# A change to a kernel

A Trainium2 kernel in raw Bass. Each change is traced through the code before it is run; then its result is given, and at the end why.

## The inputs

From the reference program:

~~~python
D_MODEL = 1024
BATCH = 1
SEQ = 1024
DEPTH = 2
DEC_BATCH = 8
DEC_SEQ = 16
PAST_LEN = 512
CHUNK = 64
N_A_LAYERS = DEPTH // 2
N_B_LAYERS = DEPTH - N_A_LAYERS
A_HEADS = 8
A_DQK = D_MODEL // 16
A_DV = D_MODEL // A_HEADS
A_QK_WIDTH = A_HEADS * A_DQK
A_V_WIDTH = A_HEADS * A_DV
A_IN_WIDTH = 2 * A_QK_WIDTH + 2 * A_V_WIDTH + 2 * A_HEADS
GATE_CAP = 15.0
B_HEADS = 16
B_HD = D_MODEL // B_HEADS
Q_BLOCK = 128
KVF_WIDTH = 2 * D_MODEL + B_HEADS
D_FF = ((8 * D_MODEL // 3 + 255) // 256) * 256
EPS = 1e-6
kernel_name = "yoco_mlstm_fox_stream_step"
_drawn_inputs = setup_inputs
def setup_inputs(seed: int = 0) -> dict:
    key = jax.random.key(seed)
    ks = jax.random.split(key, 24)
    f32 = jnp.float32
    def nrm(k, shape, scale=1.0):
        return scale * jax.random.normal(k, shape, f32)
    def w(k, shape, fan_in):
        return jax.random.normal(k, shape, f32) * fan_in ** -0.5
    def gain(k, shape):
        return 1.0 + 0.05 * jax.random.normal(k, shape, f32)
    return dict(
        x_prompt=nrm(ks[0], (BATCH, SEQ, D_MODEL)),
        x_sample=nrm(ks[1], (DEC_BATCH, DEC_SEQ, D_MODEL)),
        cache_k=nrm(ks[2], (DEC_BATCH, PAST_LEN, B_HEADS, B_HD)),
        cache_v=nrm(ks[3], (DEC_BATCH, PAST_LEN, B_HEADS, B_HD)),
        cache_logf=jax.nn.log_sigmoid(jax.random.uniform(ks[4], (DEC_BATCH, PAST_LEN, B_HEADS), f32, 1.0, 4.0)),
        state_c=nrm(ks[5], (DEC_BATCH, N_A_LAYERS, A_HEADS, A_DV, A_DQK), 0.3),
        state_n=nrm(ks[6], (DEC_BATCH, N_A_LAYERS, A_HEADS, A_DQK), 0.3),
        state_m=jax.random.uniform(ks[7], (DEC_BATCH, N_A_LAYERS, A_HEADS), f32, -1.0, 1.0),
        g_mix=gain(ks[8], (DEPTH, D_MODEL)),
        g_ffn=gain(ks[9], (DEPTH, D_MODEL)),
        w_in_a=w(ks[10], (N_A_LAYERS, D_MODEL, A_IN_WIDTH), D_MODEL),
        b_i_a=nrm(ks[11], (N_A_LAYERS, A_HEADS), 0.1),
        b_f_a=jax.random.uniform(ks[12], (N_A_LAYERS, A_HEADS), f32, 3.0, 6.0),
        g_head_a=gain(ks[13], (N_A_LAYERS, A_V_WIDTH)),
        w_out_a=w(ks[14], (N_A_LAYERS, A_V_WIDTH, D_MODEL), A_V_WIDTH),
        g_kv=gain(ks[15], (D_MODEL,)),
        w_kvf=w(ks[16], (D_MODEL, KVF_WIDTH), D_MODEL),
        b_f_b=jax.random.uniform(ks[17], (B_HEADS,), f32, 1.0, 4.0),
        g_k=gain(ks[18], (B_HD,)),
        w_qg_b=w(ks[19], (N_B_LAYERS, D_MODEL, 2 * D_MODEL), D_MODEL),
        g_q_b=gain(ks[20], (N_B_LAYERS, B_HD)),
        w_o_b=w(ks[21], (N_B_LAYERS, D_MODEL, D_MODEL), D_MODEL),
        w_gu=w(ks[22], (DEPTH, D_MODEL, 2 * D_FF), D_MODEL),
        w_down=w(ks[23], (DEPTH, D_FF, D_MODEL), D_FF),
    )
def setup_inputs(seed=0):
    import zlib
    import numpy as np
    out = dict(_drawn_inputs(seed))
    spreads = {}
    factors = {'cache_logf': 4.176, 'g_q_b': 8.0}
    for name, (base, spread) in spreads.items():
        noise = np.random.default_rng([zlib.crc32(name.encode()), seed]).standard_normal(out[name].shape)
        drawn = base * np.exp(spread * noise) if base else spread * noise
        out[name] = __import__('jax').numpy.asarray(drawn.astype(out[name].dtype))
    for name, factor in factors.items():
        out[name] = (out[name] * factor).astype(out[name].dtype)
    return out
~~~

## The kernel

This version passes the check below. Parts that the changes do not touch are left out, as marked.

~~~python
import concourse.bass as bass
from concourse import mybir
from contextlib import ExitStack, contextmanager
fp32 = mybir.dt.float32
fp32r = mybir.dt.float32r
ACT = mybir.ActivationFunctionType
ALU = mybir.AluOpType
AX = mybir.AxisListType
P = 128
D = 1024
SEQ = 1024
DEC_BATCH, DEC_SEQ, PAST = 8, 16, 512
# ... lines 13 to 782 left out
def mlstm(nc, g, qkvo, h_d, running, c_out, n_out, state_c=None, state_n=None):
# ... lines 784 to 787 left out
    with Scope(nc, tag) as s:
# ... lines 789 to 832 left out
        def exists(i):
            return not isinstance(i, int) or 0 <= i < N_C
# ... lines 835 to 838 left out
        with nc.Block() as block:
# ... lines 840 to 894 left out
            def _(pe):
# ... lines 896 to 981 left out
                def chunk(i, slot):
                    for j in range(A_PAIRS):
                        if j and exists(i + 1):
                            turn(i + 1, 1 - slot, j - 1)
                        ni, nslot, nj = ahead(i, slot, j, 2)
                        if exists(ni):
                            bias(ni, nslot, nj)
                        ni, nslot, nj = ahead(i, slot, j, 1)
                        if exists(ni):
# ... lines 991 to 1021 left out
            def _(act):
# ... lines 1023 to 1045 left out
                def chunk(i, slot):
                    for j in range(A_PAIRS):
                        u = i * A_PAIRS + j
                        if j and exists(i + 1):
                            copy_turned(i + 1, 1 - slot, j - 1)
                        ni, _, nj = ahead(i, slot, j, 2)
                        if exists(ni):
# ... lines 1053 to 1061 left out
                        if j == A_PAIRS - 1 and exists(i - 1):
# ... lines 1063 to 1079 left out
            def _(dve):
# ... lines 1081 to 1115 left out
                def chunk(i, slot):
                    for j in range(A_PAIRS):
                        u = i * A_PAIRS + j
                        if j == 1:
                            if exists(i - 1):
                                finish(i - 1, 1 - slot)
                            if exists(i + 1):
                                token_factors(i + 1, 1 - slot)
                        ni, nslot, nj = ahead(i, slot, j, 2)
                        if exists(ni):
                            argument(ni, nslot, nj)
                        ni, nslot, nj = ahead(i, slot, j, 1)
                        if exists(ni):
# ... lines 1129 to 1170 left out
        loaded, filled, made, own_made, abs_done, exp_done, sum_done, ln_done, lf_done, out_turned, out_copied, turned, copied, cum_done, stored, chain_sem, wide_made = (
            s.sem(n) for n in ("loaded", "filled", "made", "own_made", "abs", "exp", "sum", "ln", "lf_done", "out_turned", "out_copied",
                               "turned", "copied", "cum_done", "stored", "chain", "wide"))
        banks = [s.ps(f"turn{i}", [P, CB]) for i in range(2)]
        outp = s.ps("outp", [P, NT, B_H])
        with nc.Block() as block:
            @block.sync
            def _(sp):
                sp.dma_start(lf[:, :], gates_d).then_inc(loaded, 16)
                sp.dma_start(bias[:, :], b_f.rearrange("(h o) -> h o", o=1)).then_inc(loaded, 16)
                for k in range(DEC_BATCH):
                    sp.dma_start(cached[:, k], cache_logf[k].rearrange("(t p) h -> p t h", p=P)).then_inc(loaded, 16)
                sp.wait_ge(cum_done, 1)
                sp.dma_start(ncp_d, ncp[:, :]).then_inc(stored, 16)
                sp.wait_ge(out_copied, 1)
                sp.dma_start(logf_prompt[0].rearrange("(t p) h -> p t h", p=P), out[:, 0:NP, :]).then_inc(g.late_stored, 16)
                sp.dma_start(logf_sample.rearrange("s t h -> (s t) h"), out[:, NP, :]).then_inc(g.late_stored, 16)
                for k in range(DEC_BATCH):
                    sp.wait_ge(cum_done, 2 + k)
                    sp.dma_start(ncd_d[k], ncd[:, k:k + 1, :].to_broadcast((B_H, DEC_SEQ, DK))).then_inc(g.late_stored, 16)
                sp.wait_ge(stored, 16)
            @block.gpsimd
            def _(pool):
                pool.memset(ones[:, :], 1.0).then_inc(filled, 1)
                pool.memset(g.own[:, :], 1.0).then_inc(filled, 1)
                pool.memset(wide[:, :, :], 0.0).then_inc(filled, 1)
                pool.wait_ge(filled, 3)
                pool.affine_select(out=g.own[:, :], in_=g.own[:, :], compare_op=ALU.is_ge, fill=0.0,
                                   base=0, pattern=[[-DEC_SEQ, DEC_BATCH]], channel_multiplier=1).then_inc(own_made, 1)
                pool.wait_ge(own_made, 1)
                pool.affine_select(out=g.own[:, :], in_=g.own[:, :], compare_op=ALU.is_ge, fill=0.0,
                                   base=DEC_SEQ - 1, pattern=[[DEC_SEQ, DEC_BATCH]], channel_multiplier=-1).then_inc(own_made, 1)
                pool.affine_select(out=wide[:, :, :], in_=wide[:, :, :], compare_op=ALU.is_ge, fill=NEG,
                                   base=0, pattern=[[-DEC_SEQ, DEC_BATCH], [-1, DEC_SEQ]], channel_multiplier=1).then_inc(made, 1)
            @block.scalar
            def _(act):
                log_sigmoid_act(act, u[:, :], (w[:, :], lw[:, :]), (abs_done, 1), exp_done, (sum_done, 1), ln_done)
                for k in range(DEC_BATCH):
                    act.wait_ge(turned, k + 1)
                    act.activation(lall[:, k, 0:PAST], banks[k % 2][0:B_H, :], ACT.Copy).then_inc(copied, 1)
            @block.vector
            def _(dve):
                c = Chain(dve, chain_sem)
                dve.wait_ge(loaded, 16 * (2 + DEC_BATCH))
                c.link(dve.tensor_scalar(lf[:, :], lf[:, :], bias[:, :], None, ALU.add))
                log_sigmoid_dve(dve, c, lf[:, :], u[:, :], w[:, :], lw[:, :], abs_done, exp_done, sum_done, ln_done)
                dve.sem_inc(lf_done, 1)
                dve.wait_ge(filled, 3)
                dve.tensor_tensor_scan(ncp[:, :], ones[:, 0:SEQ], lf[:, 0:SEQ], 0.0, ALU.mult, ALU.subtract).then_inc(cum_done, 1)
                c.link(dve.tensor_copy(lall[:, :, PAST:DK], lf[:, SEQ:T_ALL].rearrange("h (s t) -> h s t", t=DEC_SEQ)))
                for k in range(DEC_BATCH):
                    dve.wait_ge(copied, k + 1)
                    dve.tensor_tensor_scan(ncd[:, k, :], ones[:, 0:DK], lall[:, k, :], 0.0, ALU.mult, ALU.subtract).then_inc(cum_done, 1)
                dve.wait_ge(out_turned, 1)
                dve.tensor_copy(out[:, :, :], outp[:, :, :]).then_inc(out_copied, 1)
                dve.wait_ge(own_made, 2)
                dve.wait_ge(made, 1)
                c.link(dve.tensor_reduce(g.parity[:, :], g.own[:, :].rearrange("p (c e) -> p e c", e=2), axis=AX.X, op=ALU.add))
                c.link(dve.tensor_tensor(wide[:, :, :], wide[:, :, :], spread(g.own[:, :], DEC_SEQ), ALU.mult))
                c.link(dve.tensor_reduce(g.mask_new[:, :], wide[:, :, :].rearrange("p c k -> p k c"), axis=AX.X, op=ALU.add))
            @block.tensor
            def _(pe):
                pe.wait_ge(loaded, 16 * (2 + DEC_BATCH))
                for k in range(DEC_BATCH):
                    if k >= 2:
                        pe.wait_ge(copied, k - 1)
                    for t in range(PAST_T):
                        ins = pe.transpose(banks[k % 2][0:B_H, t * P:(t + 1) * P], cached[:, k, t, :], g.ident[:, :])
                    ins.then_inc(turned, 1)
                pe.wait_ge(lf_done, 1)
                for t in range(NT):
                    ins = pe.transpose(outp[:, t, :], lf[:, t * P:(t + 1) * P], g.ident[0:B_H, 0:B_H])
                ins.then_inc(out_turned, 1)
def fox_prompt(nc, g, q_d, k_prompt, v_prompt, ncp_d, o_d, cache_k):
    UNITS = 2 * NP
    CPP = P
    SLOTS = 2
    AHEAD, PROBS = 2, 4
    kv = k_prompt.rearrange("(t p) d -> p t d", p=P)
    vv = v_prompt.rearrange("(t p) d -> p t d", p=P)
# ... lines 1251 to 1257 stand in the diff
        for u in range(UNITS):
            if with_incoming and FIRST_IN <= u < FIRST_IN + len(IN):
                at, freed_at[0] = at + 1, freed_at[0] + 1
                incoming[u] = (IN[u - FIRST_IN], at, freed_at[0])
                bank = 0
            groups[u] = []
            for a in range(0, u // 2 + 1, 4):
                bank = 1 - bank
                at, freed_at[bank] = at + 1, freed_at[bank] + 1
                groups[u].append((bank, range(a, min(a + 4, u // 2 + 1)), at, freed_at[bank]))
        return groups, incoming, at, freed_at
    every, incoming, PER_PAIR, FREED = layout(True)
    final = layout(False)[0]
    last_in, last_in_freed = incoming[FIRST_IN + len(IN) - 1][1:]
    def groups(j, u):
        return (final if not exists(j + 1) else every)[u]
    def exists(j):
        return not isinstance(j, int) or 0 <= j < B_PAIRS
    def turned_count(j, n):
        return len(IN) + j * PER_PAIR + n
    def freed_count(j, bank, n):
        return (len(IN) if bank == 0 else 0) + j * FREED[bank] + n
    with Scope(nc, "fprompt") as s:
        kq = s.sb("kq", [P, 2, NP, CPP])
        twice = s.sb("twice", [P, 2, NP * 2, 2, B_HD])
        v, ncum = s.sb("v", [P, SLOTS, NP, CPP]), s.sb("ncum", [P, SLOTS, 2, SEQ])
        kk, kl = s.sb("kk", [P, SLOTS, 2, SEQ], fp32r), s.sb("kl", [P, SLOTS, 2, SEQ], fp32r)
        qq = s.sb("qq", [P, SLOTS, 2, SEQ], fp32r)
        ident_r, mask_r = s.sb("ident_r", [P, P], fp32r), s.sb("mask_r", [P, P], fp32r)
        prob, pt = s.sb("prob", [P, PROBS, SEQ]), s.sb("pt", [P, 2, NP, P])
        mx, rs, rinv = s.sb("mx", [P, PROBS]), s.sb("rs", [P, PROBS]), s.sb("rinv", [P, 2])
        o = s.sb("o", [P, SLOTS, NP, CPP])
        (k_loaded, q_loaded, turned, in_high, scores_ready, shifted, max_done, exp_done, pv_ready, o_done, chain_sem, made) = (
            s.sem(n) for n in ("k_loaded", "q_loaded", "turned", "in_high", "scores_ready", "shifted", "max_done",
                               "exp_done", "pv_ready", "o_done", "chain", "made"))
        doubled = s.sem("doubled")
        freed = [s.sem("freed_by_dve"), s.sem("freed_by_act")]
        nc_loaded, v_loaded, stored = ([s.sem(f"{n}{i}") for i in range(SLOTS)] for n in ("nc_loaded", "v_loaded", "stored"))
        settled = s.sem("settled")
        ps = [s.ps(f"scores{e}", [P, SEQ]) for e in range(2)]
        tb = [s.ps(f"turn{i}", [P, 4, P]) for i in range(2)]
        po = [s.ps(f"o_psum{e}", [P, B_HD]) for e in range(2)]
        def pairs(engine, body, chain=None):
            run(engine, B_PAIRS // SLOTS, lambda i: [body(SLOTS * i + slot, slot) for slot in range(SLOTS)],
                chain, peel_last=True, per=SLOTS * UNITS)
        def ahead(j, slot, u):
            return (j, slot, u + AHEAD) if u + AHEAD < UNITS else (j + 1, 1 - slot, u + AHEAD - UNITS)
        def before(j, slot, u):
            return (j, slot, u - 1) if u else (j - 1, 1 - slot, UNITS - 1)
        def copy_probs(engine, copy, bank, j, u):
            for b, tiles, n, _ in groups(j, u):
                if b != bank:
                    continue
                engine.wait_ge(turned, turned_count(j, n))
                if u >= 2 or not below(j, 1):
                    engine.wait_ge(pv_ready, j * UNITS + u - 1)
                copy(pt[:, u % 2, tiles[0]:tiles[-1] + 1, :], tb[bank][:, 0:len(tiles), :]).then_inc(freed[bank], 1)
        with nc.Block() as block:
            @block.sync
            def _(sp):
                def load_kq(j):
                    cols = bass.ds(j * CPP, CPP)
                    sp.dma_start(kq[:, 0], kv[:, :, cols]).then_inc(k_loaded, 16)
                    sp.dma_start(kq[:, 1], qv[:, :, cols]).then_inc(q_loaded, 16)
                def load(j, slot):
                    cols = bass.ds(j * CPP, CPP)
                    if exists(j + 1):
                        wait(sp, doubled, 4 * j + 4)
                        load_kq(j + 1)
                    if not below(j, SLOTS):
                        wait(sp, shifted, (j - 1) * UNITS)
                    for e in range(2):
                        sp.dma_start(ncum[:, slot, e, :], ncp_d[bass.ds(2 * j + e, 1), :].to_broadcast((P, SEQ))).then_inc(nc_loaded[slot], 16)
                    if not below(j, SLOTS):
                        wait(sp, pv_ready, (j - 1) * UNITS)
                    sp.dma_start(v[:, slot], vv[:, :, cols]).then_inc(v_loaded[slot], 16)
                load_kq(0)
                pairs(sp, load)
                for slot in range(SLOTS):
                    sp.wait_ge(v_loaded[slot], 16 * (B_PAIRS // SLOTS))
            @block.gpsimd
            def _(pool):
                def double(j):
                    if not below(j, 1):
                        wait(pool, turned, len(IN) if below(j, 2) else turned_count(j - 2, last_in))
                    for part in range(2):
                        wait(pool, (k_loaded, q_loaded)[part], j * 16 + 16)
                        src = kq[:, part].rearrange("p t (e d) -> p (t e) d", d=B_HD)
                        for r in range(2):
# ... lines 1347 to 1357 stand in the diff
            @block.tensor
            def _(pe):
                def turn_in(j, slot, item, bank_count):
                    part, e, h = item
                    pe.wait_ge(doubled, 4 * j + 2 * part + 2)
                    if bank_count is not None:
                        pe.wait_ge(freed[0], bank_count)
                    for m in range(4):
                        both = twice[:, part, 2 * (4 * h + m) + e].rearrange("p r d -> p (r d)")
                        ins = pe.transpose(tb[0][:, m, :], both, g.ident[:, :])
                    ins.then_inc(turned, 1)
                def scores(j, slot, u):
                    i, e = u // 2, u % 2
                    if u >= 2 or not below(j, 1):
                        pe.wait_ge(shifted, j * UNITS + u - 1)
                    if u == 0:
                        pe.wait_ge(freed[0], len(IN) if below(j, 1) else freed_count(j - 1, 0, last_in_freed))
                    qs, width = slice(i * P, (i + 1) * P), (i + 1) * P
                    for a in range(0, width, CB):
                        b = min(a + CB, width)
                        pe.matmul(ps[e][:, a:b], qq[:, slot, e, qs], kk[:, slot, e, a:b], start=True, stop=False)
                        pe.matmul(ps[e][:, a:b], qq[0:B_HD, slot, e, qs], kl[0:B_HD, slot, e, a:b], start=False, stop=(b < width))
                    pe.matmul(ps[e][:, width - P:width], ident_r[:, :], mask_r[:, :], start=False, stop=True).then_inc(scores_ready, 1)
                def turn(j, u):
                    pe.wait_ge(exp_done, j * UNITS + u + 1)
                    for bank, tiles, n, freed_n in groups(j, u):
                        if freed_n > 1 or bank == 0 or not below(j, 1):
                            pe.wait_ge(freed[bank], freed_count(j, bank, freed_n - 1))
                        for m, t in enumerate(tiles):
                            ins = pe.transpose(tb[bank][:, m, :], prob[:, u % PROBS, t * P:(t + 1) * P], g.ident[:, :])
                        ins.then_inc(turned, 1)
                def weigh(j, slot, u):
                    i, e = u // 2, u % 2
                    for bank, tiles, n, freed_n in groups(j, u):
                        pe.wait_ge(freed[bank], freed_count(j, bank, freed_n))
                    if u >= 2 or not below(j, 1):
                        pe.wait_ge(o_done, j * UNITS + u - 1)
                    if u == 0:
                        pe.wait_ge(v_loaded[slot], (j - slot) * 8 + 16)
                    for t in range(i + 1):
                        ins = pe.matmul(po[e][:, :], pt[:, u % 2, t, :], v[:, slot, t, e * B_HD:(e + 1) * B_HD], start=(t == 0), stop=(t == i))
# ... lines 1399 to 1410 stand in the diff
                            weigh(bj, bslot, bu)
                pe.wait_ge(made, 2)
                for n, item in enumerate(IN):
                    turn_in(0, 0, item, n if n else None)
                for u in range(AHEAD):
                    scores(0, 0, u)
                pairs(pe, pair)
                weigh(B_PAIRS - 1, SLOTS - 1, UNITS - 1)
            @block.vector
            def _(dve):
                c = Chain(dve, chain_sem)
                def low_in(j, slot, item, n):
                    part, e, h = item
                    cols = slice(h * CB, (h + 1) * CB)
                    dve.wait_ge(in_high, n)
                    rows, high, low = ((slice(0, B_HD), kk, kl), (slice(B_HD, P), qq, qq))[part]
                    dve.tensor_tensor(low[rows, slot, e, cols], tb[0][rows, :, :].rearrange("p t n -> p (t n)"),
                                      f32(high[rows, slot, e, cols]), ALU.subtract).then_inc(freed[0], 1)
                def shift(j, slot, u):
                    e, width, k = u % 2, (u // 2 + 1) * P, u % PROBS
                    dve.wait_ge(scores_ready, j * UNITS + u + 1)
                    if u == 0:
                        dve.wait_ge(nc_loaded[slot], (j - slot) * 16 + 32)
                    if u >= PROBS or not below(j, 1):
                        fu, fj = (u - PROBS, j) if u >= PROBS else (u - PROBS + UNITS, j - 1)
                        dve.wait_ge(turned, turned_count(fj, groups(fj, fu)[-1][2]))
                    settle(dve, settled)
                    dve.tensor_tensor_reduce(out=prob[:, k, 0:width], in0=ps[e][:, 0:width], in1=ncum[:, slot, e, 0:width], scale=1.0, scalar=-3e38,
                                             op0=ALU.add, op1=ALU.max, accum_out=mx[:, k:k + 1]).then_inc(shifted, 1)
                    dve.wait_ge(shifted, j * UNITS + u + 1)
                    dve.tensor_scalar(mx[:, k:k + 1], mx[:, k:k + 1], -1.0, None, ALU.mult).then_inc(max_done, 1)
                def invert_sum(u):
                    c.mark(dve.reciprocal(rinv[:, u % 2:u % 2 + 1], rs[:, u % PROBS:u % PROBS + 1]))
                def scale_out(j, slot, u):
                    i, e = u // 2, u % 2
                    c.join()
                    dve.wait_ge(pv_ready, j * UNITS + u + 1)
                    if u == 0 and not below(j, SLOTS):
                        dve.wait_ge(stored[slot], (j - slot) * 8)
# ... lines 1450 to 1460 stand in the diff
                        copy_probs(dve, dve.tensor_copy, 0, j, u)
                        if exists(bj):
                            scale_out(bj, bslot, bu)
                dve.tensor_copy(ident_r[:, :], g.ident[:, :]).then_inc(made, 1)
                dve.tensor_copy(mask_r[:, :], g.mask_qk[:, :]).then_inc(made, 1)
                for n, item in enumerate(IN):
                    low_in(0, 0, item, n + 1)
                for u in range(AHEAD):
                    shift(0, 0, u)
                pairs(dve, pair, c)
                invert_sum(UNITS - 1)
                scale_out(B_PAIRS - 1, SLOTS - 1, UNITS - 1)
            @block.scalar
            def _(act):
                def high_in(j, slot, item, count):
                    part, e, h = item
                    act.wait_ge(turned, count)
                    act.activation((kk, qq)[part][:, slot, e, h * CB:(h + 1) * CB], tb[0][:, :, :].rearrange("p t n -> p (t n)"),
                                   ACT.Copy).then_inc(in_high, 1)
                def exponential(j, u):
                    k, width = u % PROBS, (u // 2 + 1) * P
                    act.wait_ge(max_done, j * UNITS + u + 1)
                    if u >= PROBS or not below(j, 1):
                        act.wait_ge(o_done, j * UNITS + u - PROBS + 1)
                    act.activation(prob[:, k, 0:width], prob[:, k, 0:width], ACT.Exp, bias=mx[:, k:k + 1],
                                   accum_out=rs[:, k:k + 1]).then_inc(exp_done, 1)
                def copy(out, in_):
                    return act.activation(out, in_, ACT.Copy)
                def pair(j, slot):
                    for u in range(UNITS):
                        if u in incoming and exists(j + 1):
                            item, n, _ = incoming[u]
                            high_in(j + 1, 1 - slot, item, turned_count(j, n))
                        copy_probs(act, copy, 1, j, u)
                        nj, _, nu = ahead(j, slot, u)
                        if exists(nj):
                            exponential(nj, nu)
                        if below(j, 1) and u == UNITS // 2:
                            act.dma_start(g.run_k[:, :, :], cache_k[0].rearrange("(t p) h d -> p t (h d)", p=P)).then_inc(g.run_k_loaded, 16)
                for n, item in enumerate(IN):
                    high_in(0, 0, item, n + 1)
                for u in range(AHEAD):
                    exponential(0, u)
                pairs(act, pair)
def fox_running(nc, g, q_d, cache_k, cache_v, k_sample, v_sample, ncd_d, half_d, o_d):
    HALVES = 2
    JH = B_PAIRS // HALVES
    NS = DEC_SEQ
    SLOTS = 2
    kc = cache_k.rearrange("s (t p) h d -> s p t (h d)", p=P)
    vc = cache_v.rearrange("s (t p) h d -> s p t (h d)", p=P)
    kn_d, vn_d = k_sample.rearrange("s t h d -> s t (h d)"), v_sample.rearrange("s t h d -> s t (h d)")
    qn_d = q_d[NT - 1].rearrange("(s t) d -> s t d", t=NS)
    with Scope(nc, "frun") as s:
        k, small = g.run_k, s.sb("small", [NS, 2, D])
        v, vn, ncum = s.sb("v", [P, SLOTS, PAST_T, D]), s.sb("vn", [NS, SLOTS, D]), s.sb("ncum", [P, SLOTS, HALVES, DK])
        kt, ktn, qb = s.sb("kt", [P, SLOTS, B_PAIRS, PAST]), s.sb("ktn", [P, B_PAIRS, NS]), s.sb("qb", [P, B_PAIRS, 2 * NS])
        prob, pt, ptn = s.sb("prob", [P, HALVES, DK]), s.sb("pt", [P, HALVES, PAST_T, P]), s.sb("ptn", [NS, HALVES, P])
        mx, rs, rinv, sel = s.sb("mx", [P, 2]), s.sb("rs", [P, 2]), s.sb("rinv", [P, 2]), s.sb("sel", [P, 2, 2])
        o = s.sb("o", [P, HALVES, B_HD])
        names = ("k_loaded", "kn_loaded", "qn_loaded", "turned", "copied", "small_turned", "kn_copied", "qn_copied", "filled", "scores_ready",
                 "shifted", "max_done", "exp_done", "p_turned", "p_copied", "pv_ready", "o_done", "chain", "moved")
        (k_loaded, kn_loaded, qn_loaded, turned, copied, small_turned, kn_copied, qn_copied, filled, scores_ready,
         shifted, max_done, exp_done, p_turned, p_copied, pv_ready, o_done, chain_sem, moved) = (s.sem(n) for n in names)
        v_loaded, vn_loaded, nc_loaded = ([s.sem(f"{n}{i}") for i in range(SLOTS)] for n in ("v_loaded", "vn_loaded", "nc_loaded"))
        stored = [s.sem(f"stored{i}") for i in range(HALVES)]
        settled, pe_settled = s.sem("settled"), s.sem("pe_settled")
        ps = s.ps("scores", [P, 2 * CB])
        tb = [s.ps(f"turn{i}", [P, 4, P]) for i in range(2)]
        tp = [s.ps(f"pturn{i}", [P, 4, P]) for i in range(2)]
        small_p, po = s.ps("small_p", [P, CB]), s.ps("o_psum", [P, P])
        def streams(engine, body, chain=None):
            run(engine, DEC_BATCH // SLOTS, lambda i: [body(SLOTS * i + slot, slot) for slot in range(SLOTS)], chain, peel_last=True)
        def exists(i):
            return not isinstance(i, int) or i < DEC_BATCH
        with nc.Block() as block:
            @block.sync
            def _(sp):
                def load(i2):
                    for slot in range(SLOTS):
# ... lines 1541 to 1574 left out
            def _(pe):
# ... lines 1576 to 1634 left out
                def stream(i, slot):
                    more = exists(i + 1)
# ... lines 1637 to 1656 left out
            def _(act):
# ... lines 1658 to 1674 left out
                def stream(i, slot):
                    more = exists(i + 1)
# ... lines 1677 to 1689 left out
            def _(dve):
# ... lines 1691 to 1726 left out
                def stream(i, slot):
# ... lines 1728 to 1732 left out
                    if exists(i + 1):
# ... lines 1734 to 1832 left out
~~~

## The check

Each version is built for the chip and then run in the instruction-level simulator with its race detector on. The run must end, and the outputs must be finite and agree with the reference within bounds. A version can fail by a data race, a semaphore race, a deadlock, NaN or inf, wrong values, a read of memory that it has not written, or a refusal by the build. The simulator fills memory that was never written with NaN and refuses most reads of bytes that still belong to an earlier tile.

## Change 1, to the kernel above

~~~diff
--- before.py
+++ after.py
@@ -1251,7 +1251,7 @@
     qv = q_d[0:NP].rearrange("t p d -> p t d")
     ov = o_d[0:NP].rearrange("t p d -> p t d")
     IN = [(part, e, h) for part in range(2) for e in range(2) for h in range(NP // 4)]
-    FIRST_IN = 6
+    FIRST_IN = 1
     def layout(with_incoming):
         at, freed_at, incoming, groups = 0, [0, 0], {}, {}
         bank = 0
@@ -1347,11 +1347,12 @@
                             pool.tensor_tensor(twice[:, part, :, r, :], src, g.one[:, :].rearrange("p (a b) -> p a b", a=1).to_broadcast(src.shape),
                                                ALU.mult).then_inc(doubled, 1)
                 def store(j, slot):
-                    if exists(j + 1):
-                        double(j + 1)
+                    if exists(j + 2):
+                        double(j + 2)
                     wait(pool, o_done, j * UNITS + UNITS)
                     pool.dma_start(ov[:, :, bass.ds(j * CPP, CPP)], o[:, slot]).then_inc(stored[slot], 16)
                 double(0)
+                double(1)
                 pairs(pool, store)
                 for slot in range(SLOTS):
                     pool.wait_ge(stored[slot], 16 * (B_PAIRS // SLOTS))
@@ -1399,12 +1400,12 @@
                     ins.then_inc(pv_ready, 1)
                 def pair(j, slot):
                     for u in range(UNITS):
+                        if u in incoming and exists(j + 1):
+                            item, n, freed_n = incoming[u]
+                            turn_in(j + 1, 1 - slot, item, freed_count(j, 0, freed_n - 1))
                         nj, nslot, nu = ahead(j, slot, u)
                         if exists(nj):
                             scores(nj, nslot, nu)
-                        if u in incoming and exists(j + 1):
-                            item, n, freed_n = incoming[u]
-                            turn_in(j + 1, 1 - slot, item, freed_count(j, 0, freed_n - 1))
                         turn(j, u)
                         bj, bslot, bu = before(j, slot, u)
                         if exists(bj):
@@ -1450,11 +1451,11 @@
                     dve.tensor_scalar(o[:, slot, i, e * B_HD:(e + 1) * B_HD], po[e][:, :], rinv[:, e:e + 1], None, ALU.mult).then_inc(o_done, 1)
                 def pair(j, slot):
                     for u in range(UNITS):
+                        if u in incoming and exists(j + 1):
+                            low_in(j + 1, 1 - slot, incoming[u][0], (j + 1) * len(IN) + u - FIRST_IN + 1)
                         nj, nslot, nu = ahead(j, slot, u)
                         if exists(nj):
                             shift(nj, nslot, nu)
-                        if u in incoming and exists(j + 1):
-                            low_in(j + 1, 1 - slot, incoming[u][0], (j + 1) * len(IN) + u - FIRST_IN + 1)
                         bj, bslot, bu = before(j, slot, u)
                         if exists(bj):
                             invert_sum(bu)
~~~

### Trace

1. Hunks in order.
   - `FIRST_IN` 6 to 1 moves the eight `incoming` units from u=6..13 to u=1..8. This renumbers `turned` and `freed`, and alters which of `tb[0]`, `tb[1]` holds each unit's groups.
   - Pool: `double(1)` joins the prologue and `store(j)` now calls `double(j + 2)`. It touches `twice`, `kq`, `doubled`, `turned`, `k_loaded` and `q_loaded`.
   - PE: `turn_in` goes ahead of `scores`. It touches `tb[0]`, `ps`, `doubled` and `freed[0]`.
   - DVE: `low_in` goes ahead of `shift`. It touches `kl`, `qq`, `in_high` and `freed[0]`.

2. Numbering. NP=8 gives UNITS=16 and len(IN)=8. In `every`, u=0 uses bank 1. Each u=1..8 takes an incoming in bank 0 and resets `bank`, so its first group is bank 1. Units 0..7 have one group, all in bank 1; units 8..15 have bank 1 then bank 0. So FREED=[16,16] and PER_PAIR=32. The incoming freed numbers are 1..8, so `last_in_freed`=8. Emission agrees: in each unit PE runs `turn_in` before `turn`, and DVE runs `low_in` before its bank 0 copy.

3. First trip, j=0, u=1. `turn(0,0)` brings `turned` to 9 and `turn_in` makes it 10. ACT waits `turned_count(0,2)`=10. PE waits `freed[0]`>=freed_count(0,0,0)=8, which the prologue's eight `low_in` supply. DVE waits `in_high`>=8+1-1+1=9, which is ACT's ninth increment. The counts match.

4. Is `twice` ready for that turn? It needs `doubled`>=4+0+2=6. Prologue `double(1)` waits `turned`>=8, supplied by the PE prologue, and `k_loaded`>=32. SP issues that load in `load(0)` after `doubled`>=4 from `double(0)`. Nothing circular.

5. Does `double(2)` overwrite data still in use? Its wait is `turned_count(0, last_in)`, the transpose of pair 0 at u=8, the last reader of pair 1's `twice`. `kq` for pair 2 is loaded in `load(1)` after `doubled`>=8, so `double(1)` has finished reading. Both buffers are single, and both overwrites are gated.

6. Middle trip, j=3. `turn_in(4,...)` at u=1 needs `doubled`>=18, from `double(4)` in `store(2)`. Pool reaches it after `store(1)` sees `o_done`>=32, reached in pair 2 u=0. It then waits for pair 2's turn at u=8, all before pair 3. The `kq` load comes in SP `load(3)`, behind `load(2)`'s waits of 16 on `shifted` and `pv_ready`. `store(2)` then needs `o_done` 48, met in pair 3 u=0. At the end, j=5 doubles pair 7, while j=6 and 7 fail `exists(j + 2)`. Eight doublings serve eight pairs.

7. Could the reordered engines block each other? At unit u, PE's `turn_in` needs bank 0 freed by work of earlier units. ACT's `high_in` follows that turn; DVE's `low_in` follows `high_in`. PE `scores(u+2)` needs the shift of unit u, done at DVE unit u-2. At u=8, `turn` on bank 0 waits for `low_in` of u=8, whose chain precedes that turn. No cycle appears.

8. Does writing `kk`/`qq` earlier overrun a reader? Slot 1-slot was last read by pair j-1's scores for unit 15, issued at its u=13. `high_in` at pair j u=1 waits for a later PE transpose. The Trainium skill's TensorE page states that MATMULs start and complete in program order. `low_in` waits `in_high` after that. `scores` at u=14 waits for freed 8 of the incoming series, so the new operands are complete.

9. With units 0..7 off bank 0, DVE makes no `copy_probs` wait for them. Does `invert_sum(u-1)` then read `rs` too early? Before it, `shift(u+2)` waits on scores issued after PE's `turn(u-1)`, which waited `exp_done`. This still covers the read. The last pair uses `final`, whose units 13..15 include bank 0, so DVE waits `turned` there.

10. Is `tb[0]` shared across engines? ACT reads, then DVE after `in_high`, then PE after `freed[0]`. `pt` writes still wait `pv_ready`. The bodies of `run`, `below` and `settle` are left out; the visible order needs nothing new of them, and no operand form changes.

11. Forecast: a pass. The riskiest access is the earlier overwrite of `twice` by `double(j + 2)`, closed by `turned_count(j - 2, last_in)`. The lost DVE bank 0 waits come second and are covered by `scores_ready`.

Verdict before the run: it passes the check (chance of passing: 90 in 100).

### Result

The version passed the check.

## Why change 1 passed

A near version deadlocked:

~~~text
DeadlockException: Deadlock detected!
simulate(): machine quiescent with 7 timeline(s) still parked — deadlock:
  Core 0: PL waits for DVE, DVE waits for ACT, ACT waits for PE, PE waits for PL.
  The program has branches, so an instruction said to be still to come may never run.
  Core 0: PL is stuck at I-11682 (DMACopy, kernel.py:1353): fprompt_o_done (Sem120) is 15 and must be >= 16. DVE I-14277 (TensorScalarPtr, kernel.py:1450) would add 1, but comes 7 instructions after I-14267, where DVE is stuck; 80 more instructions would add to it.
[cut]
~~~

From that version to this one:

~~~diff
--- before.py
+++ after.py
@@ -1252,5 +1252,5 @@
     ov = o_d[0:NP].rearrange("t p d -> p t d")
     IN = [(part, e, h) for part in range(2) for e in range(2) for h in range(NP // 4)]
-    FIRST_IN = 0
+    FIRST_IN = 1
     def layout(with_incoming):
         at, freed_at, incoming, groups = 0, [0, 0], {}, {}
@@ -1348,9 +1348,10 @@
                                                ALU.mult).then_inc(doubled, 1)
                 def store(j, slot):
-                    if exists(j + 1):
-                        double(j + 1)
+                    if exists(j + 2):
+                        double(j + 2)
                     wait(pool, o_done, j * UNITS + UNITS)
                     pool.dma_start(ov[:, :, bass.ds(j * CPP, CPP)], o[:, slot]).then_inc(stored[slot], 16)
                 double(0)
+                double(1)
                 pairs(pool, store)
                 for slot in range(SLOTS):
~~~

The weak place is the pair boundary. `o_done` 16 comes from `scale_out` of pair 0's unit 15, which DVE runs in pair 1 at u=0.

In the near version, `FIRST_IN = 0` put `turn_in(2, ...)` and `low_in(2, ...)` in that same trip, ahead of `scale_out`. PE waits there for `doubled` >= 4*2+2 = 10. With `double(j + 1)`, that count comes from `store(1)`, behind `store(0)`'s `wait(pool, o_done, j * UNITS + UNITS)`. The message shows this: Pool sees 15 and needs 16, and the increment lies 7 instructions beyond DVE's stop. The cycle is Pool, DVE, ACT, PE, Pool. That DVE stands in `low_in` is likely; the message does not name its semaphore.

This version cuts the cycle twice. `double(j + 2)` puts `double(2)` in `store(0)` before its `o_done` wait. It needs only `turned_count(0, last_in)`, reached in pair 0 at u=8, and a `kq` load gated by `doubled` >= 8, which `double(1)` supplies. `FIRST_IN = 1` also lets `scale_out` at u=0 precede the first incoming item. By the code either cut alone should suffice (not run). The rule, from code and message: before it makes a product, a producer must not wait on work that its consumer issues after needing that product.

On a chip. No chip run of this version is shown, and a pass in the simulator leaves that open.

The trace in hindsight. The forecast was right. Step 6 decided it: for pair 3 it counts `doubled` 18, finds `double(4)` in `store(2)`, and places `store(1)`'s `o_done` 32 in pair 2 at u=0, before pair 3 needs the result. That is the edge that closed the cycle in the near version. Step 11 ranks the overwrite of `twice` first; the near run shows the Pool wait to be the tighter place. The recount gives FREED [16,16], PER_PAIR 32, `last_in_freed` 8 and `in_high` 9, as written. Step 10 sets aside the left-out bodies of `run`, `below` and `settle`, on which the loop trips and peeling rest. The pass settles that doubt and the DVE order of step 9 for the simulator.

To carry over. When prefetch items move to the start of a pipelined trip, check whether their producer sits behind a wait for the previous trip's tail, and whether the consumers issue that tail after the moved items.
